# A change to a kernel

A Trainium2 kernel in Tile. Each change is traced through the code before it is run; then its result is given, and at the end why.

## The inputs

From the reference program:

~~~python
D_MODEL = 1024
BATCH = 1
SEQ = 1024
DEPTH = 1
HEAD_DIM = 64
A_Q_HEADS = 6
A_KV_HEADS = 2
A_WINDOW = 128
A_BLOCK = 128
S5_GROUP = 16
S5_CHANNELS = 256
S5_GROUPS = S5_CHANNELS // S5_GROUP
S5_STATE = 64
S5_MIN_NEG = -1e-4
C_Q_HEADS = 6
C_KV_HEADS = 2
N_BRANCH = 3
CMP_BLOCK = 32
CMP_STRIDE = 16
CMP_HIDDEN = 256
SEL_BLOCK = 64
SEL_TOPK = 16
SEL_QCHUNK = 64
C_WINDOW = 512
C_BLOCK = 128
FORCE_BONUS = 1e4
A_WIDTH = A_Q_HEADS * HEAD_DIM
A_KV_WIDTH = A_KV_HEADS * HEAD_DIM
C_WIDTH = C_Q_HEADS * HEAD_DIM
C_KV_WIDTH = C_KV_HEADS * HEAD_DIM
MIX_WIDTH = A_WIDTH + S5_CHANNELS + C_WIDTH
IN_SPLITS = (A_WIDTH, A_KV_WIDTH, A_KV_WIDTH, S5_CHANNELS, C_WIDTH,
             N_BRANCH * C_KV_WIDTH, N_BRANCH * C_KV_WIDTH, C_Q_HEADS * N_BRANCH)
IN_WIDTH = sum(IN_SPLITS)
D_FF = 4 * D_MODEL
NEG_INF = -1e30
kernel_name = "hymba_swa_s5_nsa_hybrid"
~~~

The reference program's inputs, by name, type and shape:

~~~text
x: float32 [1, 1024, 1024]
c: float32 [1, 1024]
norm1_g: float32 [1, 1024]
norm2_g: float32 [1, 1024]
w_ada: float32 [1, 1024, 6144]
b_ada: float32 [1, 6144]
w_in: float32 [1, 1024, 2066]
a_q_gain: float32 [1, 64]
a_k_gain: float32 [1, 64]
a_sinks: float32 [1, 6]
s5_a_re: float32 [1, 16, 64]
s5_a_im: float32 [1, 16, 64]
s5_log_step: float32 [1, 16]
s5_b_re: float32 [1, 16, 64, 16]
s5_b_im: float32 [1, 16, 64, 16]
s5_c_re: float32 [1, 16, 16, 64]
s5_c_im: float32 [1, 16, 16, 64]
s5_d: float32 [1, 256]
s5_w_glu: float32 [1, 256, 256]
s5_b_glu: float32 [1, 256]
c_q_gain: float32 [1, 64]
c_k_gain: float32 [1, 3, 64]
cmp_pe: float32 [1, 2, 32, 64]
cmp_w1: float32 [1, 2, 2048, 256]
cmp_b1: float32 [1, 2, 256]
cmp_w2: float32 [1, 2, 256, 64]
cmp_b2: float32 [1, 2, 64]
out_norm_g: float32 [1, 1024]
w_out: float32 [1, 1024, 1024]
w_ff1: float32 [1, 1024, 4096]
w_ff2: float32 [1, 4096, 1024]
~~~

## The kernel

This version passes the check below. Parts that the changes do not touch are left out, as marked.

~~~python
import math
from contextlib import ExitStack
import concourse.bass as bass
import concourse.tile as tile
from concourse import mybir
from concourse._compat import with_exitstack
F32 = mybir.dt.float32
F32R = mybir.dt.float32r
I32 = mybir.dt.int32
AF = mybir.ActivationFunctionType
ALU = mybir.AluOpType
AX = mybir.AxisListType
PSUM = bass.MemoryType.PSUM
S = 1024
D = 1024
DFF = 4096
NT = 8
KD = 8
NF = DFF // 128
NEG = -1e30
EPS = 1e-6
GELU_C = math.sqrt(2.0 / math.pi)
RND = 12582912.0
MAGIC = 0x5F3759DF - (3 << 23) - (1 << 31)
WGROUPS = (("su", 256), ("aq", 384), ("akv", 256), ("cq", 402), ("cmp", 256), ("ck", 256), ("cv", 256))
SLOTS = dict(k=(1088, 4), b=(1040, 41), r=(804, 2), s=(384, 6))
SMALL = 1240
def r32(ap):
    return ap.bitcast(F32R)
@with_exitstack
def trunk(ctx: ExitStack, tc: tile.TileContext, I, out, tap=lambda name, ap: None, upto=99):
    nc = tc.nc
    pinned = [()]
    class Queue:
        def __init__(self, name, engine):
            self.name, self.engine = name, engine
        def __getattr__(self, op):
            f = getattr(self.engine, op)
            def call(*a, **k):
                ins = f(*a, **k)
                if self.name in pinned[0]:
                    tc.keep_in_program_order(ins)
                return ins
            return call
    V, G, A, PE = (Queue(n, e) for n, e in (("V", nc.vector), ("G", nc.gpsimd), ("A", nc.scalar), ("P", nc.tensor)))
    sb = ctx.enter_context(tc.tile_pool(name="sb", bufs=1))
    pp = ctx.enter_context(tc.tile_pool(name="pp", bufs=1, space=PSUM))
    dr = ctx.enter_context(tc.tile_pool(name="dr", bufs=1, space=bass.MemoryType.DRAM))
    made = [0]
    def page(n, tag="b"):
        assert n <= SLOTS[tag][0]
        made[0] += 1
        return sb.tile([128, n], F32, name=f"{tag}{made[0]}", tag=tag, bufs=SLOTS[tag][1])
    pairs = [pp.tile([128, 1024], F32, name=f"pp{i}") for i in range(2)]
    sg = [pp.tile([128, 512], F32, name=f"ps{i}") for i in range(4)]
    sAB = [p[:, 0:512] for p in pairs]
    small = sb.tile([128, SMALL], F32, name="small")
    small_at = [0]
    def cols(n):
        a = small_at[0]
        small_at[0] += n
        assert small_at[0] <= SMALL
        return small[:, a:a + n]
    def split_lo(eng, lo, src, hi):
        eng.tensor_tensor(out=r32(lo), in0=src, in1=hi, op=ALU.subtract)
    def copy_hi(hi, src, scale=1.0):
        A.activation(out=r32(hi), in_=src, func=AF.Copy, scale=scale)
    def ts(o, a, s, op, s2=None, op2=None, eng=V):
        if op2 is None:
            eng.tensor_scalar(out=o, in0=a, scalar1=s, scalar2=None, op0=op)
        else:
            eng.tensor_scalar(out=o, in0=a, scalar1=s, scalar2=s2, op0=op, op1=op2)
    def tt(o, a, b, op, eng=V):
        eng.tensor_tensor(out=o, in0=a, in1=b, op=op)
    def stt(o, a, s, b, op, op2, eng=V):
        eng.scalar_tensor_tensor(out=o, in0=a, scalar=s, in1=b, op0=op, op1=op2)
    def mm3(o, lh, ll, rh, rl, start, stop):
        PE.matmul(out=o, lhsT=r32(lh), rhs=r32(rh), start=start, stop=False)
        PE.matmul(out=o, lhsT=r32(lh), rhs=r32(rl), start=False, stop=False)
        PE.matmul(out=o, lhsT=r32(ll), rhs=r32(rh), start=False, stop=stop)
    def gelu2(dst, x, w):
        A.activation(out=w, in_=x, func=AF.Square)
        ts(w, w, 0.044715, ALU.mult, 1.0, ALU.add)
        tt(w, w, x, ALU.mult)
        A.activation(out=w, in_=w, func=AF.Tanh, scale=GELU_C)
        if dst is not None:
            stt(dst, w, 1.0, x, ALU.add, ALU.mult)
    c8, c8u, vec = page(128, "s")[0:8], page(128, "s")[0:8], page(128, "s")[0:110]
    X = [page(1024) for _ in range(NT)]
    slab_of = {}
    def load_slab(j):
        slab_of[j] = [page(1024), page(1024)]
        for v in range(2):
            nc.sync.dma_start(out=slab_of[j][v], in_=I["ada1"][j, v])
    def load_x(i):
        nc.sync.dma_start(out=X[i], in_=I["x"][0, i * 128:i * 128 + 128, :])
# ... lines 97 to 103 left out
    wide = sb.tile([128, 240], F32, name="wide")
    G.memset(wide, 0.0)
    G.affine_select(out=wide, in_=wide, pattern=[[-1, 240]], compare_op=ALU.not_equal, fill=1.0,
                    base=0, channel_multiplier=1)
    ident = wide[:, 0:128]
    ones = sb.tile([128, 128], F32, name="ones")
# ... lines 110 to 112 left out
    def rstd_pool(dst, ss, n, width):
        ts(dst, ss, 1.0 / width, ALU.mult, EPS, ALU.add, eng=G)
        tt(dst, dst, mhalf.to_broadcast([128, n]), ALU.pow, eng=G)
    def rstd_newton(y, ss, t, width):
        ts(ss, ss, 1.0 / width, ALU.mult, EPS, ALU.add)
        ts(y.bitcast(I32), ss.bitcast(I32), 1, ALU.logical_shift_right)
        ts(y.bitcast(I32), y.bitcast(I32), -1, ALU.mult, MAGIC, ALU.add)
        for f in (64.0, 16.0, 4.0):
            tt(t, y, y, ALU.mult)
            stt(t, t, f, ss, ALU.mult, ALU.mult)
            stt(y, t, -3.0, y, ALU.add, ALU.mult)
    A.activation(out=c8u, in_=c8, func=AF.Tanh, scale=0.5)
# ... lines 125 to 127 left out
    A.activation(out=cT, in_=sg[2][:, 0:8], func=AF.Copy, scale=0.5)
    PE.transpose(sg[2][:, 128:238], vec, ident[0:110, 0:110])
    VT = cols(110)
    V.tensor_copy(out=VT, in_=sg[2][:, 128:238])
# ... lines 132 to 134 left out
    gqA, gqC = cols(1), cols(1)
# ... lines 136 to 139 left out
    at = 0
# ... lines 141 to 161 left out
        A.activation(out=page(1024, "k"), in_=X[i], func=AF.Square, accum_out=ss1[:, i:i + 1])
# ... lines 163 to 166 left out
    s1, sh1 = cols(8), cols(8)
    for j in range(KD):
# ... lines 169 to 172 left out
        wh, wl = wpair[j % 2]
        s0, w = slab_of[j]
        a = page(128, "s")
        ts(a, s0[:, 0:128], cT[:, 0:1], ALU.mult, 1.0, ALU.mult)
        for k in range(1, KD):
            stt(a, s0[:, k * 128:k * 128 + 128], cT[:, k:k + 1], a, ALU.mult, ALU.add)
        w3 = w.rearrange("p (k c) -> p k c", k=KD)
        tt(w3, w3, cT.rearrange("p (k o) -> p k o", o=1).to_broadcast([128, KD, 128]), ALU.mult, G)
        for m in (512, 256, 128):
            tt(w[:, 0:m], w[:, 0:m], w[:, m:2 * m], ALU.add, G)
        for v, a_, dst in ((0, a, s1), (1, w[:, 0:128], sh1)):
            pc = sg[2][:, 256 + 16 * v + j:257 + 16 * v + j]
            PE.matmul(out=pc, lhsT=a_, rhs=ones[:, 0:1], start=True, stop=True)
            if v == 0:
                ts(dst[:, j:j + 1], pc, bsc1[:, j:j + 1], ALU.add, n1g[:, j:j + 1], ALU.mult)
            else:
                ts(dst[:, j:j + 1], pc, VT[:, 16 + j:17 + j], ALU.add)
        hf = page(1024, "k")
        for half in range(2):
            b = sg[half]
            for i in range(4):
                PE.transpose(b[:, i * 128:i * 128 + 128], X[half * 4 + i][:, j * 128:j * 128 + 128], ident)
            A.activation(out=hf[:, half * 512:half * 512 + 512], in_=b, func=AF.Identity,
                         scale=s1[:, j:j + 1], bias=sh1[:, j:j + 1])
        V.tensor_copy(out=r32(hTh[j]), in_=hf)
        split_lo(V, hTl[j], hf, hTh[j])
        for t in range(NT):
            o = pairs[t // 4][:, (t % 4) * 256:(t % 4) * 256 + 256]
            mm3(o, hTh[j][:, t::8], hTl[j][:, t::8], wh, wl, j == 0 and t % 2 == 0, j == KD - 1 and t % 2 == 1)
    tap("s1", s1)
    tap("sh1", sh1)
    s5c, wgb = page(896), page(1024)
    dB, bgB = s5c[:, 0:256], s5c[:, 256:512]
    wgh, wgl = wgb[:, 0:512], wgb[:, 512:1024]
    CTr, CTn = s5c[:, 512:640], s5c[:, 640:768]
    Pf = s5c[:, 768:896].rearrange("q (i ri gp) -> q i ri gp", i=8, ri=2)
    prow = page(128, "s")[0:24]
    nc.sync.dma_start(out=prow, in_=I["s5r"])
    BB = page(512)
# ... lines 212 to 219 left out
    split_lo(G, wgl, wgr, wgh)
    PE.transpose(sg[3][:, 0:24], prow, ident[0:24, 0:24])
    PE.transpose(sg[3][:, 128:256], crow[:, 0:128], ident)
    PE.transpose(sg[3][:, 256:384], crow[:, 128:256], ident)
    prm = cols(24)
    V.tensor_copy(out=prm, in_=sg[3][:, 0:24])
    V.tensor_copy(out=CTr, in_=sg[3][:, 128:256])
    ts(CTn, sg[3][:, 256:384], -1.0, ALU.mult)
    def exp_full(o, a, k, r, bits):
        ts(r, a, -88.0, ALU.max, 88.7, ALU.min)
        ts(k, r, 1.4426950408889634, ALU.mult, RND, ALU.add)
        ts(k, k, RND, ALU.subtract)
# ... lines 232 to 234 left out
        V.tensor_copy(out=bits.bitcast(I32), in_=k)
# ... lines 236 to 255 left out
    A.activation(out=sn, in_=ph, func=AF.Sin)
    A.activation(out=cs, in_=ph, func=AF.Sin, scale=0.5)
# ... lines 258 to 261 left out
    def cmul(eng, o, a, b, w1, w2):
        m = a.shape[1]
        v1 = w1[:, 0:m * 16].rearrange("q (m ri gp) -> q m ri gp", m=m, ri=2)
        v2 = w2[:, 0:m * 16].rearrange("q (m ri gp) -> q m ri gp", m=m, ri=2)
        bc = lambda x: x.rearrange("q (m ri gp) -> q m ri gp", m=1, ri=1).to_broadcast([128, m, 2, 8])
        tt(v1, a, bc(b[:, 0, :]), ALU.mult, eng)
        tt(v2, a, bc(b[:, 1, :]), ALU.mult, eng)
        tt(o[:, :, 0, :], v1[:, :, 0, :], v2[:, :, 1, :], ALU.subtract, eng)
        tt(o[:, :, 1, :], v1[:, :, 1, :], v2[:, :, 0, :], ALU.add, eng)
# ... lines 271 to 278 left out
        G.tensor_copy(out=Pf[:, i], in_=Pr[:, 7 - i])
# ... lines 280 to 284 left out
    V.reciprocal(out=den, in_=den)
# ... lines 286 to 301 left out
    AB = [page(1024), page(1024)]
    ABv = [x.rearrange("q (gp c) -> q gp c", gp=8) for x in AB]
    w4 = lambda b: b.rearrange("q (gp r p) -> q gp r p", gp=8, r=8)
    def outer(eng, o, w, pa, xa, pb, xb, op):
        pw = lambda x: x.rearrange("q r (gp o) -> q gp r o", o=1).to_broadcast([128, 8, 8, 16])
        xw = lambda x: x.rearrange("q gp (o p) -> q gp o p", o=1).to_broadcast([128, 8, 8, 16])
        tt(w4(o), pw(pa), xw(xa), ALU.mult, eng)
        tt(w4(w), pw(pb), xw(xb), ALU.mult, eng)
        tt(o, o, w, op, eng)
# ... lines 311 to 313 left out
    aq_d = dr.tile([S, 384], F32, name="aq_d")
    cq_d = dr.tile([S, 384], F32, name="cq_d")
    mixB_d = dr.tile([128, 4096], F32, name="mixB_d")
    rqA, rqC = cols(48), cols(48)
    tq1, tq2 = cols(48), cols(48)
    rkA, rkC = cols(16), cols(32)
    gates = cols(144)
# ... lines 321 to 323 left out
    G.affine_select(out=rowok, in_=rowok, pattern=[[0, 1]], compare_op=ALU.is_ge, fill=0.0, base=-31,
                    channel_multiplier=1)
    def heads(x, n):
        return x.rearrange("p (h d) -> p h d", h=n)
    def head_ss(dst, ps, n):
        s = page(384, "s")[:, 0:n * 64]
        A.activation(out=s, in_=ps, func=AF.Square)
        V.tensor_reduce(out=dst, in_=heads(s, n), axis=AX.X, op=ALU.add)
    def load_group(name):
        return [c for kk in range(KD // 2) for c in load_w(name, kk)]
    def project(w, n, evac):
        for t in range(NT):
            o = sg[t % 2][:, 0:n]
            for k in range(KD):
                mm3(o, hTh[k][:, t * 128:t * 128 + 128], hTl[k][:, t * 128:t * 128 + 128],
                    w[k][0], w[k][1], k == 0, k == KD - 1)
            evac(t, o)
    def evac_q(dram, r, gate=False):
        def f(t, o):
            s = page(384, "s")
            A.activation(out=s, in_=o[:, 0:384], func=AF.Copy)
            nc.sync.dma_start(out=dram[t * 128:t * 128 + 128, :], in_=s)
            head_ss(r[:, t * 6:t * 6 + 6], o[:, 0:384], 6)
            if gate:
                A.activation(out=gat[:, t], in_=o[:, 384:402], func=AF.Tanh, scale=0.5)
        return f
    def kstack(src, gain, dst):
        for half in range(2):
            b = sg[2 + half]
            for i in range(4):
                PE.transpose(b[:, i * 128:i * 128 + 128], src(half * 4 + i), ident)
            for kv in range(2):
                pr = slice(kv * 64, kv * 64 + 64)
                po = slice(64 - kv * 64, 128 - kv * 64)
                d = dst(kv)[:, half * 512:half * 512 + 512]
                A.activation(out=r32(d[pr]), in_=b[pr], func=AF.Identity, scale=gain[pr])
                stt(r32(d[po]), b[pr], gain[pr], d[pr], ALU.mult, ALU.subtract)
    def vstack(dst, src):
        sv = src.rearrange("p (kv d) -> p kv d", kv=2)
        dv = dst.rearrange("p (kv x d) -> p kv x d", kv=2, x=2)
        for kv in range(2):
            A.activation(out=r32(dv[:, kv, kv]), in_=sv[:, kv], func=AF.Copy)
            tt(r32(dv[:, kv, 1 - kv]), sv[:, kv], dv[:, kv, kv], ALU.subtract)
    def knorm(raw, r, n):
        tt(raw, raw, r.rearrange("p (t h o) -> p t h o", t=8, o=1).to_broadcast([128, 8, n, 64]), ALU.mult)
    def newton_in_place(r, n):
        V.tensor_copy(out=tq2[:, 0:n], in_=r)
        rstd_newton(r, tq2[:, 0:n], tq1[:, 0:n], 64)
# ... lines 372 to 374 left out
        for half in range(2):
# ... lines 376 to 386 left out
    def group_aq(w):
        project(w, 384, evac_q(aq_d, rqA))
        newton_in_place(rqA, 48)
    def group_akv(w):
        VA = [page(1024) for _ in range(2)]
        kraw = page(1024)
        krv = kraw.rearrange("p (t c) -> p t c", t=8)
        def evac(t, o):
            A.activation(out=krv[:, t], in_=o[:, 0:128], func=AF.Copy)
            head_ss(rkA[:, t * 2:t * 2 + 2], o[:, 0:128], 2)
            vstack(VA[t // 4][:, t % 4 * 256:t % 4 * 256 + 256], o[:, 128:256])
# ... lines 398 to 400 left out
        KA = [page(1024) for _ in range(2)]
        kstack(lambda t: krv[:, t], VT[:, 73:74], lambda kv: KA[kv])
        return KA, VA
    def group_cq(w):
        project(w, 402, evac_q(cq_d, rqC, True))
        newton_in_place(rqC, 48)
        ts(gates, gates, 0.5, ALU.mult, 0.5, ALU.add)
        g0 = gat.rearrange("p t (h b) -> p t h b", b=3)[:, 0, :, 0]
        ts(g0, g0, rowok, ALU.mult)
    def raw_pair():
        r = [page(1024) for _ in range(2)]
        return r, lambda t: r[t // 4][:, t % 4 * 256:t % 4 * 256 + 256]
    def group_cmp(w):
        both, raw = raw_pair()
        project(w, 256, lambda t, o: A.activation(out=raw(t), in_=o, func=AF.Copy))
        T2 = [page(1040) for _ in range(2)]
        for i in range(2):
            to_t2(lambda t: raw(t)[:, i * 128:i * 128 + 128], T2[i])
        return T2
    def group_ck(w):
        both, raw = raw_pair()
        def evac(t, o):
            A.activation(out=raw(t), in_=o, func=AF.Copy)
            head_ss(rkC[:, t * 4:t * 4 + 4], o, 4)
# ... lines 425 to 433 left out
    def group_cv(w):
        VC = [[page(1024) for _ in range(2)] for _ in range(2)]
        def evac(t, o):
            for br in range(2):
                vstack(VC[br][t // 4][:, t % 4 * 256:t % 4 * 256 + 256], o[:, br * 128:br * 128 + 128])
        project(w, 256, evac)
        return VC
    def s5_main():
# ... lines 442 to 447 left out
        W = [[page(1024) for _ in range(2)] for _ in range(2)]
# ... lines 449 to 451 left out
        Y = [page(1024) for _ in range(2)]
# ... lines 453 to 508 left out
    def s5_readout_table():
        CA = [page(1024), page(1024)]
        wc = page(1024)
        cv3 = lambda x: x.rearrange("q (gp p) -> q gp p", gp=8)
        pf = lambda ri: Pf[:, :, ri, :]
        outer(G, CA[0], wc, pf(0), cv3(CTr), pf(1), cv3(CTn), ALU.add)
        outer(G, CA[1], wc, pf(0), cv3(CTn), pf(1), cv3(CTr), ALU.subtract)
        return CA
    def s5_rotation_table():
        uw = cols(32).rearrange("q (t ri gp) -> q t ri gp", t=2, ri=2)
        ucw1, ucw2 = cols(16), cols(16)
        G.tensor_copy(out=uw[:, 0, 0, :], in_=cs)
        G.tensor_copy(out=uw[:, 0, 1, :], in_=sn)
        T = [page(1024), page(1024)]
# ... lines 523 to 546 left out
        MG = page(1024)
# ... lines 548 to 551 left out
    def s5_carry(Sj, T, MG):
# ... lines 553 to 558 left out
        t1, t2 = page(1024, "k"), page(1024, "k")
# ... lines 560 to 565 left out
        V.tensor_tensor_scan(out=qi, data0=MG, data1=zi, initial=0.0, op0=ALU.mult, op1=ALU.add)
        tt(t1, qi, Ti, ALU.mult, G)
        V.tensor_tensor_scan(out=qr, data0=MG, data1=zr, initial=0.0, op0=ALU.mult, op1=ALU.add)
# ... lines 569 to 576 left out
        H = []
# ... lines 578 to 583 left out
    def s5_readout(Y, CA, H):
        BD = [[page(1024) for _ in range(2)] for _ in range(2)]
# ... lines 586 to 697 left out
        A.activation(out=hT2, in_=b[:, 0:256], func=AF.Copy, scale=0.5)
# ... lines 699 to 727 left out
    mod_d = dr.tile([4, 1024], F32, name="mod_d")
    def ada2(v):
        a = page(1024)
        for k in range(KD):
            sl = page(1024)
            nc.sync.dma_start(out=sl, in_=wada[k * 128:k * 128 + 128, v * D:v * D + D])
            if k == 0:
                ts(a, sl, cT[:, 0:1], ALU.mult, 1.0, ALU.mult, eng=G)
            else:
                ts(sl, sl, cT[:, k:k + 1], ALU.mult, 1.0, ALU.mult, eng=G)
                tt(a, a, sl, ALU.add, G)
        r = page(1024)[0:1]
        nc.sync.dma_start(out=r, in_=I["rowv"][:, 1158 + (v - 2) * D:1158 + (v - 1) * D])
        for h in range(2):
            c = slice(h * 512, h * 512 + 512)
            PE.matmul(out=sg[3][0:1], lhsT=ones[:, 0:1], rhs=a[:, c], start=True, stop=True)
            tt(r[:, c], sg[3][0:1], r[:, c], ALU.add)
        if v == 4:
            g = page(1024)[0:1]
            nc.sync.dma_start(out=g, in_=I["rowv"][:, 5254:6278])
            stt(r, r, 1.0, g, ALU.add, ALU.mult)
        nc.sync.dma_start(out=mod_d[v - 2:v - 1, :], in_=r)
    def mod_row(dst, v):
        nc.sync.dma_start(out=dst, in_=mod_d[v - 2:v - 1, :].to_broadcast([128, 1024]))
    T, MG = s5_rotation_table()
# ... lines 753 to 756 left out
    H = s5_carry(Sj, T, MG)
    CA = s5_readout_table()
    KA, VA = group_akv(w)
# ... lines 760 to 767 left out
    KC = [page(1088, "k") for _ in range(4)]
    Ksel, Kwin = KC[0:2], KC[2:4]
    cmc, Vcb = page(896), page(256)
    b1B = cmc[:, 0:512].rearrange("p (i n) -> p i n", i=2)
# ... lines 772 to 774 left out
    nc.sync.dma_start(out=cmc[:, 640:896], in_=I["cw2"])
    Vcmp = [Vcb[:, i * 128:i * 128 + 128] for i in range(2)]
    ssk, rsk = cols(1), cols(1)
    compress(0, T2[0])
    ada2(3)
    group_ck(w)
    w = load_group("cv")
    compress(1, T2[1])
    ada2(4)
    VC = group_cv(w)
    ada2(5)
    for kv in range(2):
        tap(f"KA{kv}", KA[kv])
        tap(f"Ksel{kv}", Ksel[kv])
        tap(f"Kwin{kv}", Kwin[kv])
        tap(f"Vcmp{kv}", Vcmp[kv][0:64])
    tap("gates", gates)
    tap("rqA", rqA)
    tap("rqC", rqC)
    if upto <= 3:
        return
    mS, mWA, mCb = page(1024), page(896), page(512)
    mW, mA = mWA[:, 0:640], mWA[:, 640:896]
    for m in (mS, mWA, mCb):
        G.memset(m, 0.0)
    def causal(ap):
        G.affine_select(out=ap, in_=ap, pattern=[[-1, 128]], compare_op=ALU.is_ge, fill=NEG, base=0,
                        channel_multiplier=1)
    def far(ap):
        G.affine_select(out=ap, in_=ap, pattern=[[1, 128]], compare_op=ALU.is_gt, fill=NEG, base=0,
                        channel_multiplier=-1)
    far(mA[:, 0:128])
# ... lines 807 to 810 left out
    G.affine_select(out=mCb.rearrange("p (n c) -> p n c", n=8), in_=mCb.rearrange("p (n c) -> p n c", n=8),
                    pattern=[[128, 8], [-16, 64]], compare_op=ALU.is_ge, fill=NEG, base=-31, channel_multiplier=1)
    nsink = cols(6)
    nc.sync.dma_start(out=nsink, in_=I["rowv"][:, 1152:1158].to_broadcast([128, 6]))
    ts(nsink, nsink, -1.0, ALU.mult)
    WO = {}
    def load_wo(f, ga1B):
        raw = page(1024)
        nc.sync.dma_start(out=raw, in_=I["wo"][f])
        stt(raw, raw, VT[:, 64 + f:65 + f], ga1B, ALU.mult, ALU.mult)
        h, l = page(1024), page(1024)
        copy_hi(h, raw)
        split_lo(V, l, raw, h)
        WO[f] = (h, l)
    s_i, t_i, s_n = [0], [0], [0]
    sm8 = cols(160)
    def spair():
        s_i[0] += 1
        return pairs[s_i[0] % 2]
    def tbank():
        t_i[0] += 1
        return sg[t_i[0] % 3]
    def smalls():
        s_n[0] += 1
        a = (s_n[0] % 8) * 20
        return sm8[:, a:a + 20]
    def merge(*lanes):
        todo = []
        for i, (steps, a, b) in enumerate(lanes):
            for j, s in enumerate(steps):
                todo.append((a + (b - a) * (j + 0.5) / len(steps), i, j, s))
        for _, _, _, s in sorted(todo, key=lambda x: x[:3]):
            s()
    def q_steps(u, n, kv, dram, r, gcol):
        def load():
            raw = page(384, "s")
            nc.sync.dma_start(out=raw, in_=dram[n * 128:n * 128 + 128, :])
            q_raw[gcol is gqA, n] = raw
        def scale():
            qd = page(384, "s")
            c0 = n * 6 + kv * 3
            four = lambda x: x.to_broadcast([128, 3, 2, 64])
            tt(qd.rearrange("p (h o d) -> p h o d", h=3, o=2),
               four(q_raw[gcol is gqA, n][:, kv * 192:kv * 192 + 192].rearrange("p (h o d) -> p h o d", h=3, o=1)),
               four(r[:, c0:c0 + 3].rearrange("p (h o d) -> p h o d", o=1, d=1)), ALU.mult, G)
            u.append(qd)
        def turn():
            qd = u.pop()
            b = tbank()
            for g in range(3):
                PE.transpose(b[:, g * 128:g * 128 + 128], qd[:, g * 128:g * 128 + 128], ident)
            q = page(768)
            A.activation(out=r32(q[:, 0:384]), in_=b[:, 0:384], func=AF.Identity, scale=gcol)
            stt(r32(q[:, 384:768]), b[:, 0:384], gcol, q[:, 0:384], ALU.mult, ALU.subtract)
            u.append(q)
        return ([load] if kv == 0 else []) + [scale], [turn]
    def scores(S_, off, u, g, K, k0, w):
        done = 0
        while done < w:
            a = off + done
            m = min(w - done, 512 - a % 512)
            for p_ in range(2):
                PE.matmul(out=S_[:, a:a + m], lhsT=r32(u[:, p_ * 384 + g * 128:p_ * 384 + g * 128 + 128]),
                          rhs=r32(K[:, k0 + done:k0 + done + m]), start=(p_ == 0), stop=(p_ == 1))
            done += m
    def mask_max(S_, m, acc):
        V.tensor_tensor_reduce(out=S_, in0=S_, in1=m, scale=-1.0, scalar=1e30, op0=ALU.add, op1=ALU.min, accum_out=acc)
    def pv_steps(parts, o, first, last):
        got = []
        def turn(i):
            pf_, vs, nk = parts[i]
            b = tbank()
            for g in range(3):
                PE.transpose(b[0:nk, g * 128:g * 128 + 128], pf_(g), ident)
            u = page(768)
            copy_hi(u[0:nk, 0:384], b[0:nk, 0:384])
            split_lo(V, u[0:nk, 384:768], b[0:nk, 0:384], u[0:nk, 0:384])
            got.append(u)
        def mult(i):
            _, vs, nk = parts[i]
            for p_ in range(2):
                PE.matmul(out=o, lhsT=r32(vs[0:nk, :]), rhs=r32(got[i][0:nk, p_ * 384:p_ * 384 + 384]),
                          start=(first and i == 0 and p_ == 0), stop=(last and i == len(parts) - 1 and p_ == 1))
        def step(i):
            if i < len(parts):
                turn(i)
            if i >= LAG:
                mult(i - LAG)
        return [lambda i=i: step(i) for i in range(len(parts) + LAG)]
    def combine(dst, o, kv):
        mine, other = slice(kv * 64, kv * 64 + 64), slice(64 - kv * 64, 128 - kv * 64)
        t = page(384, "s")
        A.activation(out=t[mine], in_=o[other], func=AF.Copy)
        tt(dst[mine], o[mine], t[mine], ALU.add)
    def finish_steps(st, o):
        def parts():
            u = page(768)
            copy_hi(u[:, 0:384], o)
            split_lo(V, u[:, 384:768], o, u[:, 0:384])
            t = page(384, "s")
            A.activation(out=t, in_=o, func=AF.Square)
            st.append((u, t))
        def norm():
            u, t = st.pop()
            z = tbank()[:, 0:1]
            for g in range(3):
                PE.matmul(out=z, lhsT=t[:, g * 128:g * 128 + 128], rhs=ones[:, 0:1], start=(g == 0), stop=(g == 2))
            sm = smalls()
            V.tensor_copy(out=sm[:, 0:1], in_=z)
            rstd_pool(sm[:, 1:2], sm[:, 0:1], 1, 384)
            st.append(lambda i: (u[:, i * 128:i * 128 + 128], u[:, 384 + i * 128:512 + i * 128]))
            st.append(sm[:, 1:2])
        return [parts, norm]
    def proj_steps(n, fs, st):
        def half(dh):
            o = tbank()
            c = slice(dh * 512, dh * 512 + 512)
            for i, f in enumerate(fs):
                h, l = st[0](i)
                mm3(o, h, l, WO[f][0][:, c], WO[f][1][:, c], i == 0, i == len(fs) - 1)
            if st[1] is None:
                tt(x2[n][:, c], o, x2[n][:, c], ALU.add)
            else:
                stt(x2[n][:, c], o, st[1], x2[n][:, c], ALU.mult, ALU.add)
        return [lambda: half(0), lambda: half(1)]
    def a_soft(n, kv, u, parts):
        S_ = spair()
        sm = smalls()
        nm, l, es = sm[:, 0:3], sm[:, 3:6], sm[:, 6:9]
        c0, w, k0 = (0, 256, (n - 1) * 128) if n else (128, 128, 0)
        P = []
        for kb in ([n - 1, n] if n else [0]):
            c = 128 * (kb - n + 1)
            parts.append((lambda g, c=c: P[0][:, g * 256 + c:g * 256 + c + 128],
                          VA[kb // 4][:, kb % 4 * 256 + kv * 128:kb % 4 * 256 + kv * 128 + 128], 128))
        def mult():
            for g in range(3):
                scores(S_, g * 256 + c0, u[0], g, KA[kv], k0, w)
        def top():
            for g in range(3):
                a = g * 256 + c0
                mask_max(S_[:, a:a + w], mA[:, c0:256], nm[:, g:g + 1])
            ns = nsink[:, kv * 3:kv * 3 + 3]
            tt(nm, nm, ns, ALU.min)
            tt(es, nm, ns, ALU.subtract)
        def expo():
            P.append(page(768))
            for g in range(3):
                a = g * 256 + c0
                A.activation(out=P[0][:, a:a + w], in_=S_[:, a:a + w], func=AF.Exp, scale=-1.0, bias=nm[:, g:g + 1],
                             accum_out=l[:, g:g + 1])
            A.activation(out=es, in_=es, func=AF.Exp)
            tt(l, l, es, ALU.add)
            V.reciprocal(out=l, in_=l)
            for g in range(3):
                a = g * 256 + c0
                ts(P[0][:, a:a + w], P[0][:, a:a + w], l[:, g:g + 1], ALU.mult, 1.0, ALU.mult, eng=G)
        return [mult, top, expo]
    def c_soft(n, kv, br, u, parts):
        tail = n == NT - 1
        K = (Ksel if br == 1 else Kwin)[kv]
        k0 = 0 if br == 1 else max(0, n - 4) * 128
        w = 128 * (n + 1) if br == 1 else 128 * min(n + 1, 5)
        has_c = (br == 2) == tail
        W_ = w + (64 if has_c else 0)
        off = 0 if W_ <= 512 else 512 - W_ // 2
        key0 = (0 if has_c else 64) if br == 1 else k0
        at = 64 if (has_c and br == 1) else 0
        segs = [(br, at, w, mS[:, 1024 - w:1024] if br == 1 else mW[:, 640 - w:640])]
        if has_c:
            segs.append((0, 0 if br == 1 else w, 64, mCb[:, n * 64:n * 64 + 64]))
        sm = smalls()
        nm, l = sm[:, 0:9], sm[:, 9:18]
        gv = gat[:, n, kv * 9:kv * 9 + 9]
        Pts, Ss = [], []
        for b_, a, m, _ in segs:
            for kk in range(0, m, 128):
                if b_ == 0:
                    vs = Vcmp[kv]
                else:
                    kb = (k0 + kk) // 128
                    vs = VC[br - 1][kb // 4][:, kb % 4 * 256 + kv * 128:kb % 4 * 256 + kv * 128 + 128]
                nk = min(128, m - kk)
                parts.append((lambda g, a=a + kk, nk=nk: Pts[g][:, a:a + nk], vs, nk))
        def mult(g):
            Ss.append(spair())
            scores(Ss[g], off, u[0], g, K, key0, W_)
            for b_, a, m, mk in segs:
                i = g * 3 + b_
                mask_max(Ss[g][:, off + a:off + a + m], mk, nm[:, i:i + 1])
        def expo(g):
            Pt = page(W_)
            Pts.append(Pt)
            for b_, a, m, mk in segs:
                i = g * 3 + b_
                A.activation(out=Pt[:, a:a + m], in_=Ss[g][:, off + a:off + a + m], func=AF.Exp, scale=-1.0,
                             bias=nm[:, i:i + 1], accum_out=l[:, i:i + 1])
        def norm(g):
            i0, i1 = g * 3 + min(x[0] for x in segs), g * 3 + max(x[0] for x in segs) + 1
            if len(segs) == 2 and br == 2:
                i1, st = g * 3 + 3, 2
            else:
                st = 1
            lv = l[:, i0:i1:st]
            V.reciprocal(out=lv, in_=lv)
            tt(lv, lv, gv[:, i0:i1:st], ALU.mult)
            for b_, a, m, _ in segs:
                i = g * 3 + b_
                ts(Pts[g][:, a:a + m], Pts[g][:, a:a + m], l[:, i:i + 1], ALU.mult, 1.0, ALU.mult, eng=G)
        return [lambda: mult(0), lambda: (mult(1), expo(0)), lambda: (norm(0), mult(2), expo(1)),
                lambda: (norm(1), expo(2)), lambda: norm(2)]
    LAG = 2
    PIN = "PVA"
    q_raw, o_of = {}, {}
    ga1B = page(1024)
    mod_row(ga1B, 2)
    x2 = [page(1024) for _ in range(NT)]
    for t in range(NT):
        nc.sync.dma_start(out=x2[t], in_=I["x"][0, t * 128:t * 128 + 128, :])
    for f in range(5):
        load_wo(f, ga1B)
    h2h = [None, None]
    h2l = [None, None]
    ss2, rs2 = cols(8), cols(8)
    sB = {}
    def norm2_steps(t):
        hf = t // 4
        hold = []
        def scale():
            if h2h[hf] is None:
                if not sB:
                    sB[3], sB[4] = page(1024), page(1024)
                    mod_row(sB[3], 3)
                    mod_row(sB[4], 4)
                h2h[hf] = [page(1024) for _ in range(4)]
                h2l[hf] = [page(1024) for _ in range(4)]
            h = page(1024)
            A.activation(out=h, in_=x2[t], func=AF.Square, accum_out=ss2[:, t:t + 1])
            rstd_pool(rs2[:, t:t + 1], ss2[:, t:t + 1], 1, D)
            stt(h, x2[t], rs2[:, t:t + 1], sB[4], ALU.mult, ALU.mult)
            tt(h, h, sB[3], ALU.add)
            hold.append(h)
        def turn(q4):
            b = tbank()
            for e in range(2):
                k = q4 * 2 + e
                PE.transpose(b[:, e * 128:e * 128 + 128], hold[0][:, k * 128:k * 128 + 128], ident)
            c = t % 4 * 128
            hh, hl = (x[hf][q4].rearrange("d (e t) -> d e t", e=2)[:, :, c:c + 128] for x in (h2h, h2l))
            bv = b[:, 0:256].rearrange("d (e t) -> d e t", e=2)
            copy_hi(hh, bv)
            split_lo(V, hl, bv, hh)
        return [scale], [lambda q4=q4: turn(q4) for q4 in range(4)]
    units = [("a", n, kv, 0) for n in range(NT) for kv in range(2)]
    units += [("c", n, kv, br) for n in reversed(range(NT)) for kv in range(2) for br in (1, 2)]
    Q = {}
    def q_of(i):
        if i >= len(units):
            return [], []
        m, n, kv, br = units[i]
        if (m, n, kv) in Q:
            return [], []
        Q[m, n, kv] = []
        return q_steps(Q[m, n, kv], n, kv, *((aq_d, rqA, gqA) if m == "a" else (cq_d, rqC, gqC)))
    def soft_of(i, parts):
        if i >= len(units):
            return []
        m, n, kv, br = units[i]
        if m == "a":
            return a_soft(n, kv, Q[m, n, kv], parts)
        return c_soft(n, kv, br, Q[m, n, kv], parts)
    def after_steps(m, n):
        st = []
        steps = finish_steps(st, o_of[m, n])
        if m == "c":
            return steps + proj_steps(n, [5, 6, 7], st)
        mb = []
        def load():
            t = page(512)
            nc.gpsimd.dma_start(out=r32(t).rearrange("p (x t) -> p x t", x=4),
                                in_=mixB_d.rearrange("p (x t) -> p x t", x=4)[:, :, n * 128:n * 128 + 128])
            mb.append(lambda i: (t[:, i * 128:i * 128 + 128], t[:, 256 + i * 128:384 + i * 128]))
            mb.append(None)
        return [load, steps[0]] + proj_steps(n, [3, 4], mb) + [steps[1]] + proj_steps(n, [0, 1, 2], st)
    for i in range(2):
        for s in sum(q_of(i), []):
            s()
    pinned[0] = PIN
    parts = []
    for s in soft_of(0, parts):
        s()
    late = []
    norm2_at = {(3, 1, 2): 7, (2, 0, 2): 6, (2, 1, 2): 5, (1, 0, 2): 4}
    n2 = []
    for i, (m, n, kv, br) in enumerate(units):
        if kv == 0 and br < 2:
            o_of[m, n] = page(384, "s")
        o = sg[3][:, 0:384]
        nxt = []
        pre_q, turn_q = q_of(i + 2)
        soft = soft_of(i + 1, nxt)
        values = pv_steps(parts, o, br < 2, br != 1)
        if br != 1:
            values.append(lambda: combine(o_of[m, n], o, kv))
        merge((pre_q, 0, 0.2), (soft, 0, 0.85), (values, 0, 1), (late, 0.1, 1), (turn_q, 0.5, 0.9), (n2, 0.1, 0.9))
        late = after_steps(m, n) if kv == 1 and br != 1 else []
        n2 = []
        if (n, kv, br) in norm2_at and m == "c":
            n2 = sum(norm2_steps(norm2_at[n, kv, br]), [])
        parts = nxt
        if (m, n, kv) == ("a", NT - 1, 0):
            for f in range(5, 8):
                load_wo(f, ga1B)
    ga2B = None
    def load_ff(i):
        raw = page(1024, "k")
        nc.sync.dma_start(out=raw, in_=I["ff1"][i])
        a = (page(1024), page(1024))
        copy_hi(a[0], raw)
        split_lo(G, a[1], raw, a[0])
        raw = page(1024, "k")
        nc.sync.dma_start(out=raw, in_=I["w_ff2"][0, i * 128:i * 128 + 128, :])
        tt(raw, raw, ga2B, ALU.mult, G)
        b = (page(1024), page(1024))
        copy_hi(b[0], raw)
        split_lo(G, b[1], raw, b[0])
        return a, b
    def ff1(a, f, half):
        o = sAB[half]
        for k in range(KD):
            c = slice(k % 2 * 512, k % 2 * 512 + 512)
            w = slice(k * 128, k * 128 + 128)
            mm3(o, a[0][:, w], a[1][:, w], h2h[half][k // 2][:, c], h2l[half][k // 2][:, c], k == 0, k == KD - 1)
        r = page(512, "k")
        A.activation(out=r, in_=o, func=AF.Relu)
        A.activation(out=r, in_=r, func=AF.Square)
        c = slice(half * 512, half * 512 + 512)
        V.tensor_copy(out=r32(f[0][:, c]), in_=r)
        split_lo(V, f[1][:, c], r, f[0][:, c])
    def ff2(f, b, last):
        for t in range(NT):
            for dh in range(2):
                o = sg[(t * 2 + dh) % 4]
                s, c = slice(t * 128, t * 128 + 128), slice(dh * 512, dh * 512 + 512)
                mm3(o, f[0][:, s], f[1][:, s], b[0][:, c], b[1][:, c], True, True)
                tt(x2[t][:, c], o, x2[t][:, c], ALU.add)
            if last:
                nc.sync.dma_start(out=out[t * 128:t * 128 + 128, :], in_=x2[t])
    pinned[0] = ()
    ga2B = page(1024)
    mod_row(ga2B, 5)
    nxt = load_ff(0)
    for s in late:
        s()
    for t in (3, 2, 1, 0):
        for s in sum(norm2_steps(t), []):
            s()
    prev = None
    for i in range(NF):
        (a, b), nxt = nxt, None
        f = (page(1024), page(1024))
        ff1(a, f, 1)
        if i + 1 < NF:
            nxt = load_ff(i + 1)
        ff1(a, f, 0)
        if prev is not None:
            ff2(*prev, False)
        prev = (f, b)
    ff2(*prev, True)
def pack(inputs):
    import numpy as np
    I = {k: np.asarray(v) for k, v in inputs.items()}
    f = lambda a: np.ascontiguousarray(a)
# ... lines 1184 to 1201 left out
    span = lambda *ab: np.concatenate([np.arange(a, b) for a, b in ab])
    cols = [span((640, 896)), span((0, 384)), span((384, 640)), span((896, 1280), (2048, 2066)),
            span((1280, 1408), (1664, 1792)), span((1408, 1664)), span((1792, 2048))]
    group = lambda a: a.reshape(4, 2, 128, -1).transpose(0, 2, 1, 3).reshape(-1)
    return dict(
        x=f(I["x"]), c8=f(I["c"].reshape(8, 128)), vec=f(vec), s5r=f(s5r),
        s5b=f(s5b.transpose(1, 3, 0, 2, 4).reshape(128, 256)),
        s5c=f(s5c.transpose(2, 3, 0, 1, 4).reshape(128, 256)),
        wglu=f(I["s5_w_glu"][0].reshape(2, 128, 256).transpose(1, 0, 2).reshape(128, 512)),
        rowv=f(np.concatenate([I["s5_d"][0], I["s5_b_glu"][0], I["cmp_b1"][0].reshape(-1), I["cmp_b2"][0].reshape(-1),
                               I["a_sinks"][0], I["b_ada"][0][2048:], I["norm2_g"][0]])[None]),
        cw1=f(I["cmp_w1"][0].reshape(2, 4, 4, 128, 256).transpose(0, 1, 3, 2, 4).reshape(2, 4, 128, 1024)),
        cw2=f(I["cmp_w2"][0].reshape(2, 2, 128, 64).transpose(2, 0, 1, 3).reshape(128, 256)),
        ada1=f(np.stack([wa[:, :, 1], wa[:, :, 0]]).transpose(3, 0, 2, 1, 4).reshape(8, 2, 128, 1024)),
        w_ada=f(I["w_ada"]),
        w_in=f(np.concatenate([group(wi[:, c]) for c in cols])),
        wo=f(np.concatenate([wog(wo[0:384]), wo[384:640].reshape(2, 128, 1024), wog(wo[640:1024])])),
        ff1=f(I["w_ff1"][0].reshape(8, 128, 32, 128).transpose(2, 1, 0, 3).reshape(32, 128, 1024)),
        w_ff2=f(I["w_ff2"]),
    )
def kernel(**inputs):
    import concourse.bacc as _bacc
    from concourse.bass_utils import run_bass_kernel_spmd as _run
    nc = _bacc.Bacc("TRN2", target_bir_lowering=False, num_devices=1)
    arrays = {f"in_{k}_dram": a for k, a in pack(inputs).items()}
    I = {k[3:-5]: nc.dram_tensor(k, a.shape, mybir.dt.from_np(a.dtype), kind="ExternalInput").ap()
         for k, a in arrays.items()}
    out = nc.dram_tensor("out_0_dram", (S, D), F32, kind="ExternalOutput").ap()
    with tile.TileContext(nc) as tc:
        trunk(tc, I, out)
    r = _run(nc, [arrays], core_ids=[0])
    return r.results[0]["out_0_dram"].reshape(1, S, D)
~~~

## The check

Each version is built for the chip and then run in the instruction-level simulator with its race detector on. The run must end, and the outputs must be finite and agree with the reference within bounds. A version can fail by a data race, a semaphore race, a deadlock, NaN or inf, wrong values, a read of memory that it has not written, or a refusal by the build. The simulator fills memory that was never written with NaN and refuses most reads of bytes that still belong to an earlier tile. Tile gives a tile its slot at its first write; tiles of one tag take their slots in the order in which the code first writes them, while other ready work may be reordered; a deadlock over slots is found when the kernel is built. The race detector takes semaphore waits and drains, with what follows from them, as order. Queue order serves between TensorE's matmuls and transposes, except in the row-tile case below; on another engine it does not order a compute instruction's write after an earlier compute instruction's read, whatever the distance. It also counts as data races, when nothing orders them, two engines on one PSUM bank and 32-partition quadrant, reads included; two matmuls from different row tiles of one tiling mode into one bank and quadrant; and two Pool instructions in which different Q7 cores both read or both write the same 16 partitions, the cores being counted from each operand's start partition. A wait on an engine's compute instruction covers its earlier compute instructions. Most reads of SBUF or PSUM bytes last written under another tensor's name are refused, padding included.

## Change 1, to the kernel above

~~~diff
--- before.py
+++ after.py
@@ -834,13 +834,14 @@
         s_n[0] += 1
         a = (s_n[0] % 8) * 20
         return sm8[:, a:a + 20]
-    def merge(*lanes):
-        todo = []
-        for i, (steps, a, b) in enumerate(lanes):
-            for j, s in enumerate(steps):
-                todo.append((a + (b - a) * (j + 0.5) / len(steps), i, j, s))
-        for _, _, _, s in sorted(todo, key=lambda x: x[:3]):
-            s()
+    plan = []
+    def at(steps, t0, t1):
+        for j, f in enumerate(steps):
+            plan.append((t0 + (t1 - t0) * (j + 0.5) / len(steps), len(plan), f))
+    def run_plan():
+        for _, _, f in sorted(plan, key=lambda x: x[:2]):
+            f()
+        plan.clear()
     def q_steps(u, n, kv, dram, r, gcol):
         def load():
             raw = page(384, "s")
@@ -902,8 +903,9 @@
         t = page(384, "s")
         A.activation(out=t[mine], in_=o[other], func=AF.Copy)
         tt(dst[mine], o[mine], t[mine], ALU.add)
-    def finish_steps(st, o):
+    def finish_steps(st, o_):
         def parts():
+            o = o_()
             u = page(768)
             copy_hi(u[:, 0:384], o)
             split_lo(V, u[:, 384:768], o, u[:, 0:384])
@@ -922,9 +924,9 @@
             st.append(sm[:, 1:2])
         return [parts, norm]
     def proj_steps(n, fs, st):
-        def half(dh):
-            o = tbank()
-            c = slice(dh * 512, dh * 512 + 512)
+        def quarter(dq):
+            o = tbank()[:, 0:256]
+            c = slice(dq * 256, dq * 256 + 256)
             for i, f in enumerate(fs):
                 h, l = st[0](i)
                 mm3(o, h, l, WO[f][0][:, c], WO[f][1][:, c], i == 0, i == len(fs) - 1)
@@ -932,7 +934,7 @@
                 tt(x2[n][:, c], o, x2[n][:, c], ALU.add)
             else:
                 stt(x2[n][:, c], o, st[1], x2[n][:, c], ALU.mult, ALU.add)
-        return [lambda: half(0), lambda: half(1)]
+        return [lambda dq=dq: quarter(dq) for dq in range(4)]
     def a_soft(n, kv, u, parts):
         S_ = spair()
         sm = smalls()
@@ -1019,8 +1021,9 @@
                 ts(Pts[g][:, a:a + m], Pts[g][:, a:a + m], l[:, i:i + 1], ALU.mult, 1.0, ALU.mult, eng=G)
         return [lambda: mult(0), lambda: (mult(1), expo(0)), lambda: (norm(0), mult(2), expo(1)),
                 lambda: (norm(1), expo(2)), lambda: norm(2)]
-    LAG = 2
-    PIN = "PVA"
+    LAG = 1
+    A_DUR, A_LEAD, A_GAP, C_PART, C_FIX, C_LEAD, C_GAP = 5.5, 6.0, 2.0, 1.0, 0.5, 1.0, 2.0
+    PIN = ""
     q_raw, o_of = {}, {}
     ga1B = page(1024)
     mod_row(ga1B, 2)
@@ -1063,27 +1066,11 @@
         return [scale], [lambda q4=q4: turn(q4) for q4 in range(4)]
     units = [("a", n, kv, 0) for n in range(NT) for kv in range(2)]
     units += [("c", n, kv, br) for n in reversed(range(NT)) for kv in range(2) for br in (1, 2)]
-    Q = {}
-    def q_of(i):
-        if i >= len(units):
-            return [], []
-        m, n, kv, br = units[i]
-        if (m, n, kv) in Q:
-            return [], []
-        Q[m, n, kv] = []
-        return q_steps(Q[m, n, kv], n, kv, *((aq_d, rqA, gqA) if m == "a" else (cq_d, rqC, gqC)))
-    def soft_of(i, parts):
-        if i >= len(units):
-            return []
-        m, n, kv, br = units[i]
-        if m == "a":
-            return a_soft(n, kv, Q[m, n, kv], parts)
-        return c_soft(n, kv, br, Q[m, n, kv], parts)
     def after_steps(m, n):
         st = []
-        steps = finish_steps(st, o_of[m, n])
+        finish = finish_steps(st, lambda: o_of[m, n])
         if m == "c":
-            return steps + proj_steps(n, [5, 6, 7], st)
+            return finish, proj_steps(n, [5, 6, 7], st)
         mb = []
         def load():
             t = page(512)
@@ -1091,36 +1078,46 @@
                                 in_=mixB_d.rearrange("p (x t) -> p x t", x=4)[:, :, n * 128:n * 128 + 128])
             mb.append(lambda i: (t[:, i * 128:i * 128 + 128], t[:, 256 + i * 128:384 + i * 128]))
             mb.append(None)
-        return [load, steps[0]] + proj_steps(n, [3, 4], mb) + [steps[1]] + proj_steps(n, [0, 1, 2], st)
-    for i in range(2):
-        for s in sum(q_of(i), []):
-            s()
-    pinned[0] = PIN
-    parts = []
-    for s in soft_of(0, parts):
-        s()
-    late = []
+        return [load] + finish, proj_steps(n, [3, 4], mb) + proj_steps(n, [0, 1, 2], st)
     norm2_at = {(3, 1, 2): 7, (2, 0, 2): 6, (2, 1, 2): 5, (1, 0, 2): 4}
-    n2 = []
-    for i, (m, n, kv, br) in enumerate(units):
+    T, Q = 0.0, {}
+    for m, n, kv, br in units:
+        parts = []
+        if (m, n, kv) not in Q:
+            Q[m, n, kv] = u = []
+            pre, turn = q_steps(u, n, kv, *((aq_d, rqA, gqA) if m == "a" else (cq_d, rqC, gqC)))
+        else:
+            pre = turn = []
+        if m == "a":
+            soft = a_soft(n, kv, Q[m, n, kv], parts)
+            dur, lead, gap = A_DUR, A_LEAD, A_GAP
+        else:
+            soft = c_soft(n, kv, br, Q[m, n, kv], parts)
+            dur = len(parts) * C_PART + C_FIX
+            lead, gap = dur * C_LEAD, C_GAP
+        s0 = T - lead - gap
+        at(pre, s0 - 8, s0 - 5)
+        at(turn, s0 - 3, s0 - 2)
+        at(soft, s0, T - gap)
         if kv == 0 and br < 2:
-            o_of[m, n] = page(384, "s")
+            at([lambda m=m, n=n: o_of.update({(m, n): page(384, "s")})], T, T)
         o = sg[3][:, 0:384]
-        nxt = []
-        pre_q, turn_q = q_of(i + 2)
-        soft = soft_of(i + 1, nxt)
         values = pv_steps(parts, o, br < 2, br != 1)
         if br != 1:
-            values.append(lambda: combine(o_of[m, n], o, kv))
-        merge((pre_q, 0, 0.2), (soft, 0, 0.85), (values, 0, 1), (late, 0.1, 1), (turn_q, 0.5, 0.9), (n2, 0.1, 0.9))
-        late = after_steps(m, n) if kv == 1 and br != 1 else []
-        n2 = []
-        if (n, kv, br) in norm2_at and m == "c":
-            n2 = sum(norm2_steps(norm2_at[n, kv, br]), [])
-        parts = nxt
+            values.append(lambda m=m, n=n, kv=kv: combine(o_of[m, n], o, kv))
+        at(values, T, T + dur)
+        T += dur
+        if kv == 1 and br != 1:
+            fin, proj = after_steps(m, n)
+            at(fin, T, T + 3)
+            at(proj, T + 3, T + 3 + (9 if m == "a" else 5))
+            T += 0 if m == "a" else 3
+        if m == "c" and (n, kv, br) in norm2_at:
+            at(sum(norm2_steps(norm2_at[n, kv, br]), []), T + 2, T + 8)
         if (m, n, kv) == ("a", NT - 1, 0):
-            for f in range(5, 8):
-                load_wo(f, ga1B)
+            at([lambda f=f: load_wo(f, ga1B) for f in range(5, 8)], T, T + 3)
+    pinned[0] = PIN
+    run_plan()
     ga2B = None
     def load_ff(i):
         raw = page(1024, "k")
@@ -1160,8 +1157,6 @@
     ga2B = page(1024)
     mod_row(ga2B, 5)
     nxt = load_ff(0)
-    for s in late:
-        s()
     for t in (3, 2, 1, 0):
         for s in sum(norm2_steps(t), []):
             s()
~~~

### Trace

1. The diff, hunk by hunk.
- `merge` becomes `plan`, `at`, `run_plan`: a global list sorted by (time, insertion index). `at` rebinds an earlier name `at = 0`.
- `finish_steps` takes a thunk for the output tile (tag s).
- `proj_steps`: four 256-column quarters in place of two 512-column halves, each on one `tbank()`.
- `LAG` 2 to 1, `PIN` "PVA" to "", and timing constants.
- `q_of` and `soft_of` go; `after_steps` returns two lists.
- The unit loop builds all steps first, then `run_plan()` executes them. This moves the calls of `page` (tags b and s), `spair`, `tbank` and `smalls`.
- The trailing `late` loop goes.

2. Names and closures. Does rebinding `T` or `at` break an earlier user? `T` goes to `s5_carry` as an argument before the rebinding. `c_soft` assigns its own local `at`. The bodies of `load_w` and the lines after `at = 0` are left out; the printed groups that use `load_w` have run by then. Loop lambdas bind `m=m, n=n, kv=kv`; `after_steps` closes over its own arguments. `o_of.update` sits at T, before any `combine` of that row.

3. Q order. Block n of "a" has its kv=0 unit at T = 11n, so s0 = 11n-8: load at 11n-15.25, scale at 11n-13.75, turn at 11n-10.5, scores at 11n-7. The kv=1 scale is at 11n-9, after the load. Each `u[0]` exists before its scores; for "c", br=2 reuses the q made for br=1.

4. Score banks. `S_ = spair()` in `a_soft` now runs while planning, so "a" unit k gets `pairs[(k+1) % 2]`. Its steps are at T-7, T-5, T-3; the next unit's first is T-1.5, so none overlap. The first "c" `mult` gets `pairs[1]` at 78.35, while unit 15 holds `pairs[0]` until 79.5; `mult(1)` at 80.05 retakes it later. For n=0, `expo(1)` of (0,0,2) and `mult(0)` of (0,1,1) tie at T-2.75; insertion index puts the older unit first. The pairs hold.

5. Projection quarters. `o` is [128,256] in one bank and `c` is 256 wide; the WO slices and `x2[n][:, c]` match. Each quarter starts its own group and is read in its own step. Nothing wrong in shape.

6. Slots of tag b, 41. Around `load_wo` at 83, 84, 85: VC 4, masks 3, Vcb 1, x2 8, WO 10, ga1B 1, VA[1] 1 make 28; KA was last read at 75.5 and VA[0] in block 4. At 84 add WO[5] 2, the c q 1, `Pt` 3, unit 15's P 1, finish u 1, one value u 1, then raw, h, l 3: 40. At 93.19, with WO complete (32), 6 `Pt`, q, finish u, mix and the older u make 42, and a new u makes 43. Is that a deadlock? `mult(i - LAG)` and the transposes of the remaining `turn` steps need no new page, and with `PIN` empty they may go ahead of the blocked copy and free the older u and the unit's three `Pt`. Near row 3's norm2 the count reaches about 41 in the same way. No cycle is shown, though the margin is thin.

7. Tag s, 6 slots: in the "a" phase raw 1, qd up to 1, `o_of` 1, and the temporaries of `combine` or `parts`. That stays at about 5.

8. `smalls()`, `a = (s_n[0] % 8) * 20`: eight rotating column groups of one tile. Who draws, and when? `a_soft` and `c_soft` call it in their bodies, outside any step, so all draws now happen while planning: 16 + 32 = 48. `finish_steps.norm` calls it inside a step, so its draws start at 49 during `run_plan()`. Formerly the two were interleaved. Does a norm group now coincide with a live unit group?
- "a" unit k is draw k+1, group (k+1) % 8.
- The norm of block n is draw 49+n, group (n+1) % 8.

9. Times for block n. Its second unit ends at E = 11(n+1). `at(fin, T, T + 3)` has three steps, so norm is at E+2.5. `at(proj, T + 3, T + 12)` has eight steps; the last four use `st[1]` = `sm[:, 1:2]` at E+8.06, E+9.19, E+10.31, E+11.44. A unit's `top` writes `nm = sm[:, 0:3]` at 5.5k-5.
- First trip, n=0: norm group 1, live 13.5 to 22.44. Tops inside: k=4 at 17 (group 5). No clash.
- Middle trip, n=4: norm is draw 53, group 5, at 57.5. Unit k=12 (draw 13, group 5) has `top` at 66-5 = 61. The quarters with `st[1]` run at 63.06, 64.19, 65.31, 66.44.
- Last trip, n=7: norm group 0 at 90.5, alongside c groups.

10. The n=4 clash in code order. At 57.5 `rstd_pool(sm[:, 1:2], sm[:, 0:1], 1, 384)` writes group 5, column 1. At 61 `mask_max(S_[:, a:a + w], mA[:, c0:256], nm[:, g:g + 1])` with g=1 writes that same column, and `tt(nm, nm, ns, ALU.min)` rewrites it. From 63.06 `stt(x2[n][:, c], o, st[1], x2[n][:, c], ALU.mult, ALU.add)` reads it. Could dependency tracking rescue the value? `sm8` is one tile and the accesses are ordered as written, so the read faithfully gets the negated maximum of unit 12 instead of the reciprocal RMS. This is no race, and the bytes are written under the same name. Rows 512 to 639 of `x2` get the whole A branch scaled by an unrelated number.

11. A second clash, n=5: norm at 68.5 takes draw 54, group 6. Unit k=13 is draw 14, group 6, with top at 66.5 and expo at 71.5-3 = 68.5. The tie goes to the step inserted earlier, the norm. So `bias=nm[:, g:g + 1]` for heads 0 and 1 becomes a sum of squares and its reciprocal root, while `es` keeps the old shift, and the sink weight is wrong. Overflow of Exp would need the score plus this sum to pass about 88, which the printed lines do not settle. An average over up to 256 keys makes it likely small.

12. Remaining places. `PIN` empty leaves ordering to tracked dependencies; the language generates the semaphores. `sg[3]` remains one accumulating bank, and its steps of successive units do not interleave, since each `values` lies within [T, T+dur]. All last-row steps are in the plan, so dropping the `late` loop loses nothing.

13. Weighing. The slot margin is tight but no cycle was shown, so a build deadlock is possible rather than shown. The `smalls` clash at n=4 follows from code order on every schedule and gives finite, wrong factors; the n=5 clash adds to it and might overflow only with large values. The forecast is wrong values.

Verdict before the run: it gives wrong values (chance of passing: 4 in 100).

### Result

The version produced NaN or inf.

~~~text
NonfiniteError: dt.float32@pp0_63_set:[[1024, 128], [1, 256]]_acted has 16384 nonfinite elements, 50%
~~~

## Why change 1 failed

Another version passed the same check. Against the failing version (the hunks that bear on the fault; 10 others are left out):

~~~diff
--- before.py
+++ after.py
@@ -823,7 +803,7 @@
         split_lo(V, l, raw, h)
         WO[f] = (h, l)
     s_i, t_i, s_n = [0], [0], [0]
-    sm8 = cols(160)
+    sm8, fin8 = cols(160), cols(8)
     def spair():
         s_i[0] += 1
         return pairs[s_i[0] % 2]
@@ -903,7 +883,7 @@
         t = page(384, "s")
         A.activation(out=t[mine], in_=o[other], func=AF.Copy)
         tt(dst[mine], o[mine], t[mine], ALU.add)
-    def finish_steps(st, o_):
+    def finish_steps(st, n, o_):
         def parts():
             o = o_()
             u = page(768)
@@ -917,7 +897,7 @@
             z = tbank()[:, 0:1]
             for g in range(3):
                 PE.matmul(out=z, lhsT=t[:, g * 128:g * 128 + 128], rhs=ones[:, 0:1], start=(g == 0), stop=(g == 2))
-            sm = smalls()
+            sm = fin8[:, n % 4 * 2:n % 4 * 2 + 2]
             V.tensor_copy(out=sm[:, 0:1], in_=z)
             rstd_pool(sm[:, 1:2], sm[:, 0:1], 1, 384)
             st.append(lambda i: (u[:, i * 128:i * 128 + 128], u[:, 384 + i * 128:512 + i * 128]))
@@ -1068,7 +1044,7 @@
     units += [("c", n, kv, br) for n in reversed(range(NT)) for kv in range(2) for br in (1, 2)]
     def after_steps(m, n):
         st = []
-        finish = finish_steps(st, lambda: o_of[m, n])
+        finish = finish_steps(st, n, lambda: o_of[m, n])
         if m == "c":
             return finish, proj_steps(n, [5, 6, 7], st)
         mb = []
~~~

`smalls()` rotates eight 20-column groups by draw order. The change makes `a_soft` and `c_soft` draw while planning (48 draws), but `norm` in `finish_steps` still draws while `run_plan()` executes. Norm n of the A blocks is therefore draw 49+n, group (n+1) % 8, and A unit k holds group (k+1) % 8.

Block 5: `norm` is at 66+2.5 = 68.5, group 6. Unit 13 (n=6, kv=1) also has group 6: `top` at 66.5, `expo` at 63.5+5 = 68.5. The times tie exactly, and the norm was inserted first. `V.tensor_copy(out=sm[:, 0:1], in_=z)` thus overwrites `nm[:, 0:1]` with a sum of squares, and `expo` uses it as `bias`. Exp then overflows.

The message fits: unit 13 uses `pairs[0]` (pp0), width 256. The masks leave 127-r plus r+1 = 128 keys visible in row r, so 128 × 128 = 16384 elements, 50%. Masked keys hold about 1e30 after the negation and give 0. Overflow at every visible key is likely head 0; the message names no unit.

The deciding rule is the code's own group arithmetic. `fin8 = cols(8)` with `sm = fin8[:, n % 4 * 2:n % 4 * 2 + 2]` separates the columns, a cure. The accesses run in this order as written, so a chip would be harmed too.

The trace in hindsight. Step 11 found this very clash, tie included, and then set it aside: "An average over up to 256 keys makes it likely small." That was assumed. The masks show 128 keys per row, not 256, and z sums 384 squares, so a mean square of about 0.23 already reaches 88. No printed line bounds the value, while `bias=nm[:, g:g + 1]` without the maximum removes the only guard on Exp. NaN or inf should have ranked ahead of wrong values, because a non-finite result of Exp stops the run before any comparison.

Step 10's second fault, block 4's scale replaced by unit 12's negated maximum, follows from the code: `top` at 61, reads from 63.06. It would give wrong rows 512 to 639; the run stopped without showing it. The passing version has neither fault, since `fin8` is never drawn from `smalls()`.

Step 4's "The pairs hold" stands: it checked the first c unit and the tie at n=0, and the printed step times bear it out.

To carry over. When a change splits planning from execution, check every rotating allocator called in both phases: number the draws and compare the lifetimes of equal slots. Where the overwritten value is an Exp bias holding the negated maximum, treat overflow as open unless a line bounds the score plus the new value.
